# A change to a kernel

A Trainium2 kernel in Tile. Each change is traced through the code before it is run; then its result is given, and at the end why.

## The inputs

From the reference program:

~~~python
D_MODEL = 1024
BATCH = 1
SEQ = 512
DEPTH = 1
HEAD_DIM = 64
A_HEADS = 8
B_HEADS = 8
IDX_HEADS = 8
IDX_DIM = 64
DILATED_PATTERNS = ((128, 1), (512, 4), (2048, 16))
TOPK_MAX = 256
D_A = A_HEADS * HEAD_DIM
D_B = B_HEADS * HEAD_DIM
D_FF = ((8 * D_MODEL + 767) // 768) * 256
ROPE_THETA = 10000.0
RMS_EPS = 1e-6
BLOCK = 128
ATTN_SCALE = HEAD_DIM ** -0.5
IDX_SCALE = (IDX_DIM ** -0.5) * (IDX_HEADS ** -0.5)
IN_SPLITS = (D_A, D_A, D_A, D_B, HEAD_DIM, HEAD_DIM, IDX_HEADS * IDX_DIM, IDX_DIM, IDX_HEADS, D_MODEL, D_MODEL)
IN_OFFSETS = tuple(int(o) for o in np.cumsum(IN_SPLITS)[:-1])
D_IN = int(sum(IN_SPLITS))
kernel_name = 'hybrid_dilated_dsa_gated_block'
_drawn_inputs = setup_inputs
def setup_inputs(seed: int = 0) -> dict:
    key = jax.random.key(seed)
    ks = jax.random.split(key, 12)
    f32 = jnp.float32
    def dense(k, shape, fan_in):
        return jax.random.normal(k, shape, f32) * fan_in ** -0.5
    def gain(k, shape):
        return 1.0 + 0.02 * jax.random.normal(k, shape, f32)
    return {
        'x': jax.random.normal(ks[0], (BATCH, SEQ, D_MODEL), f32),
        'norm_mix': gain(ks[1], (DEPTH, D_MODEL)),
        'w_in': dense(ks[2], (DEPTH, D_MODEL, D_IN), D_MODEL),
        'w_up_a': dense(ks[3], (DEPTH, D_A, D_MODEL), D_A),
        'w_up_b': dense(ks[4], (DEPTH, D_B, D_MODEL), D_B),
        'w_out': dense(ks[5], (DEPTH, D_MODEL, D_MODEL), D_MODEL),
        'norm_ffn': gain(ks[6], (DEPTH, D_MODEL)),
        'w_gate': dense(ks[7], (DEPTH, D_MODEL, D_FF), D_MODEL),
        'w_up': dense(ks[8], (DEPTH, D_MODEL, D_FF), D_MODEL),
        'w_down': dense(ks[9], (DEPTH, D_FF, D_MODEL), D_FF),
        'norm_final': gain(ks[10], (D_MODEL,)),
    }
def setup_inputs(seed=0):
    import zlib
    import numpy as np
    out = dict(_drawn_inputs(seed))
    spreads = {}
    factors = {'norm_mix': 4.492, 'norm_ffn': 3.75, 'norm_final': 2.921}
    for name, (base, spread) in spreads.items():
        noise = np.random.default_rng([zlib.crc32(name.encode()), seed]).standard_normal(out[name].shape)
        drawn = base * np.exp(spread * noise) if base else spread * noise
        out[name] = __import__('jax').numpy.asarray(drawn.astype(out[name].dtype))
    for name, factor in factors.items():
        out[name] = (out[name] * factor).astype(out[name].dtype)
    return out
~~~

## The kernel

This version passes the check below.

~~~python
import math
from contextlib import ExitStack, contextmanager
import numpy as np
import concourse.bass as bass
import concourse.tile as tile
from concourse import mybir
from concourse._compat import with_exitstack
from concourse.masks import make_identity
F32 = mybir.dt.float32
F32R = mybir.dt.float32r
AF = mybir.ActivationFunctionType
ALU = mybir.AluOpType
P = 128
T = 512
D = 1024
KT = D // P
NB = T // P
HD = 64
NH = 8
DFF = 2816
NF = DFF // P
D_IN = 4808
TOPK = 128
EPS = 1e-6
NEG = -1.0e30
LOWEST = -3.0e38
ATTN_SCALE = HD ** -0.5
IDX_SCALE = (64 ** -0.5) * (8 ** -0.5)
QA, KA, VA, QB, KB, VB, QI, KI, WI, GA, GB = (
    0, 512, 1024, 1536, 2048, 2112, 2176, 2688, 2752, 2760, 3784)
@with_exitstack
def hybrid_block(ctx: ExitStack, tc: tile.TileContext, x, norm_mix, w_in, w_up_a, w_up_b, w_out,
                 norm_ffn, w_gate, w_up, w_down, norm_final, c_rope, c_mask, out):
    nc = tc.nc
    x2 = x.rearrange("b t d -> (b t) d")
    out2 = out.rearrange("b t d -> (b t) d")
    win, wua, wub, wo = w_in[0], w_up_a[0], w_up_b[0], w_out[0]
    wg, wu, wd = w_gate[0], w_up[0], w_down[0]
    const = ctx.enter_context(tc.tile_pool(name="const", bufs=1))
    wp = ctx.enter_context(tc.tile_pool(name="wp", bufs=1))
    kp = ctx.enter_context(tc.tile_pool(name="kp", bufs=1))
    small = ctx.enter_context(tc.tile_pool(name="small", bufs=4))
    levels = {}
    @contextmanager
    def level(n):
        saved = tc.cur_priority
        tc.cur_priority = levels.get(n, 1000000 * n)
        try:
            yield
        finally:
            levels[n] = tc.cur_priority
            tc.cur_priority = saved
    def k2(dt=F32, name="k2"):
        return kp.tile([P, 512], dt, tag="k2", bufs=K2, name=name)
    K2, RAW, WB = 48, 5, 8
    ident = const.tile([P, P], F32, name="ident")
    make_identity(nc, ident)
    xs = []
    tc.cur_priority = 1000000
    def load_x(b):
        halves = []
        for h in range(2):
            t = k2(name=f"x_{b}_{h}")
            nc.sync.dma_start(t, x2[b * P:(b + 1) * P, h * 512:(h + 1) * 512])
            halves.append(t)
        return halves
    WMAX = 512
    cnt = [0]
    def chunk(src, cols, kts=KT, per=2):
        res = []
        n = sum(c for _, c in cols)
        sv = src.rearrange("(k p) c -> p k c", p=P)
        for k0 in range(0, kts, per):
            a = min(per, kts - k0)
            raw = wp.tile([P, WMAX], F32, tag="raw", bufs=RAW, name="raw")[:, :a * n].rearrange("p (a c) -> p a c", a=a)
            o = 0
            for c0, cn in cols:
                nc.sync.dma_start(raw[:, :, o:o + cn], sv[:, k0:k0 + a, c0:c0 + cn])
                o += cn
            hi = wp.tile([P, WMAX], F32R, tag="whi", bufs=WB, name="whi")[:, :a * n].rearrange("p (a c) -> p a c", a=a)
            lo = wp.tile([P, WMAX], F32R, tag="wlo", bufs=WB, name="wlo")[:, :a * n].rearrange("p (a c) -> p a c", a=a)
            nc.scalar.activation(hi, raw, AF.Copy)
            cnt[0] += 1
            eng = nc.gpsimd if cnt[0] % 2 == 0 else nc.vector
            eng.tensor_tensor(lo, raw, hi.bitcast(F32), op=ALU.subtract)
            for j in range(a):
                res.append((hi[:, j], lo[:, j]))
        return res
    def mm3(o, l, r, start, stop):
        nc.tensor.matmul(o, l[0], r[0], start=start, stop=False)
        nc.tensor.matmul(o, l[0], r[1], start=False, stop=False)
        nc.tensor.matmul(o, l[1], r[0], start=False, stop=stop)
    ps_stack = ExitStack()
    ps = ps_stack.enter_context(tc.tile_pool(name="ps", bufs=1, space=bass.MemoryType.PSUM))
    def acc(name="acc"):
        return ps.tile([P, 512], F32, tag="acc", bufs=2, name=name)
    def trp(name="tr"):
        return ps.tile([P, 512], F32, tag="tr", bufs=2, name=name)
    def sps(name="s"):
        return ps.tile([P, 512], F32, tag="s", bufs=3, name=name)
    gs = const.tile([16, P], F32, name="gs")
    nc.sync.dma_start(gs[0:8, :], norm_mix.rearrange("o (k p) -> (o k) p", p=P))
    nc.sync.dma_start(gs[8:16, :], norm_ffn.rearrange("o (k p) -> (o k) p", p=P))
    xs.append(load_x(0))
    W_I1 = chunk(win, [(QI, 256)])
    for b in range(1, NB):
        xs.append(load_x(b))
    rope = const.tile([P, NB, 2, HD], F32, name="rope")
    nc.sync.dma_start(rope, c_rope)
    gp = trp("gp")
    nc.tensor.transpose(gp[:, :16], gs, ident[:16, :16])
    gT = const.tile([P, 16], F32, name="gT")
    nc.vector.tensor_copy(gT, gp[:, :16])
    def rstd_of(ss, n, name):
        v = small.tile([P, n], F32, name=f"{name}_v")
        nc.vector.tensor_scalar(v, ss, 1.0 / D, EPS, op0=ALU.mult, op1=ALU.add)
        s = small.tile([P, n], F32, name=f"{name}_s")
        nc.scalar.activation(s, v, AF.Sqrt)
        r = const.tile([P, n], F32, name=f"{name}_r")
        nc.vector.reciprocal(r, s)
        t = small.tile([P, n], F32, name=f"{name}_t")
        for _ in range(2):
            nc.vector.tensor_tensor(t, r, r, op=ALU.mult)
            nc.vector.tensor_tensor(t, t, v, op=ALU.mult)
            nc.vector.tensor_scalar(t, t, -0.5, 1.5, op0=ALU.mult, op1=ALU.add)
            nc.vector.tensor_tensor(r, r, t, op=ALU.mult)
        return r
    def row_bcast(r, name, alloc=trp):
        p_ = alloc("rb")
        for b in range(NB):
            nc.tensor.transpose(p_[:, b * P:(b + 1) * P], r[:, b:b + 1].to_broadcast([P, P]), ident)
        t = k2(name=name)
        nc.vector.tensor_copy(t, p_)
        return t
    hT = [(k2(F32R, f"hTh{k}"), k2(F32R, f"hTl{k}")) for k in range(KT)]
    ss1 = const.tile([P, NB], F32, name="ss1")
    ssh = const.tile([P, NB, 2], F32, name="ssh")
    for b in range(NB):
        for kk in range(0, KT, 4):
            p_ = trp("xT")
            for j in range(4):
                k = kk + j
                nc.tensor.transpose(p_[:, j * P:(j + 1) * P], xs[b][k // 4][:, (k % 4) * P:(k % 4 + 1) * P], ident)
            for j in range(4):
                k = kk + j
                hi, lo = hT[k]
                nc.scalar.activation(hi[:, b * P:(b + 1) * P], p_[:, j * P:(j + 1) * P], AF.Copy, scale=gT[:, k:k + 1])
                nc.vector.scalar_tensor_tensor(lo[:, b * P:(b + 1) * P], p_[:, j * P:(j + 1) * P], gT[:, k:k + 1],
                                               hi[:, b * P:(b + 1) * P].bitcast(F32), op0=ALU.mult, op1=ALU.subtract)
        for h in range(2):
            jk = k2(name="junk")
            nc.scalar.activation(jk, xs[b][h], AF.Square, accum_out=ssh[:, b, h:h + 1])
    nc.vector.tensor_tensor(ss1, ssh[:, :, 0], ssh[:, :, 1], op=ALU.add)
    rs1 = rstd_of(ss1, NB, "rs1")
    def proj(W, n, b):
        p_ = acc("proj")
        for k in range(KT):
            hi, lo = hT[k]
            mm3(p_[:, :n], (hi[:, b * P:(b + 1) * P], lo[:, b * P:(b + 1) * P]), W[k], k == 0, k == KT - 1)
        return p_
    def rope_to(z, src, nh, b):
        r = rs1[:, b:b + 1]
        s3 = src.rearrange("p (h d) -> p h d", d=HD)
        t1 = k2(name="t1")[:, :nh * HD]
        t2 = k2(name="t2")[:, :nh * HD]
        t13 = t1.rearrange("p (h d) -> p h d", d=HD)
        t23 = t2.rearrange("p (h d) -> p h d", d=HD)
        C = rope[:, b, 0, :].unsqueeze(1).to_broadcast([P, nh, HD])
        Sn = rope[:, b, 1, 0:32].unsqueeze(1).to_broadcast([P, nh, 32])
        Sp = rope[:, b, 1, 32:64].unsqueeze(1).to_broadcast([P, nh, 32])
        nc.vector.scalar_tensor_tensor(t13, s3, r, C, op0=ALU.mult, op1=ALU.mult)
        nc.vector.scalar_tensor_tensor(t23[:, :, 0:32], s3[:, :, 32:64], r, Sn, op0=ALU.mult, op1=ALU.mult)
        nc.vector.scalar_tensor_tensor(t23[:, :, 32:64], s3[:, :, 0:32], r, Sp, op0=ALU.mult, op1=ALU.mult)
        nc.gpsimd.tensor_tensor(z, t1, t2, op=ALU.add)
    def heads_T(zs, slot, name):
        p_ = trp(name)
        for b in range(NB):
            nc.tensor.transpose(p_[:, b * P:(b + 1) * P], zs[b][:, slot * P:(slot + 1) * P], ident)
        hi, lo = k2(F32R, name + "h"), k2(F32R, name + "l")
        nc.scalar.activation(hi, p_, AF.Copy)
        nc.vector.tensor_tensor(lo, p_, hi.bitcast(F32), op=ALU.subtract)
        return hi, lo
    def mqa_proj(base, W1, extra, name):
        z1 = [k2(name=f"z1{name}{b}")[:, :256] for b in range(NB)]
        z2 = [k2(name=f"z2{name}{b}")[:, :384] for b in range(NB)]
        for b in range(NB):
            p_ = proj(W1, 256, b)
            rope_to(z1[b], p_[:, :256], 4, b)
        n2 = 328 if extra == "wi" else 384
        W2 = chunk(win, [(base + 256, n2)], per=1)
        for b in range(NB):
            p_ = proj(W2, n2, b)
            rope_to(z2[b][:, :320], p_[:, :320], 5, b)
            nc.gpsimd.tensor_copy(z2[b][:, 320:384], z2[b][:, 256:320])
            if extra == "wi":
                nc.vector.tensor_scalar(wis[:, b, :], p_[:, 320:328], rs1[:, b:b + 1], IDX_SCALE, op0=ALU.mult, op1=ALU.mult)
            else:
                nc.scalar.activation(vb_h[:, b, 64:128], p_[:, 320:384], AF.Copy, scale=rs1[:, b:b + 1])
                nc.vector.scalar_tensor_tensor(vb_l[:, b, 64:128], p_[:, 320:384], rs1[:, b:b + 1],
                                               vb_h[:, b, 64:128].bitcast(F32), op0=ALU.mult, op1=ALU.subtract)
        if extra == "wi":
            project_va(0)
        return [heads_T(z2, 2, f"{name}k"), heads_T(z1, 0, f"{name}0"), heads_T(z1, 1, f"{name}1"),
                heads_T(z2, 0, f"{name}2"), heads_T(z2, 1, f"{name}3")]
    at_stack = ExitStack()
    ap = at_stack.enter_context(tc.tile_pool(name="ap", bufs=1))
    va_h = [ap.tile([P, NB, 192], F32R, tag="vah", bufs=4, name=f"vah{p}") for p in range(4)]
    va_l = [ap.tile([P, NB, 192], F32R, tag="val", bufs=4, name=f"val{p}") for p in range(4)]
    for t in va_h + va_l:
        nc.gpsimd.memset(t[:, :, 64:128].bitcast(F32), 0.0)
    def project_va(c, between=None):
        W = chunk(win, [(VA + 256 * c, 256)])
        for b in range(NB):
            p_ = proj(W, 256, b)
            for pp in range(2):
                src = p_[:, pp * P:(pp + 1) * P].rearrange("p (s d) -> p s d", s=2)
                vh = va_h[2 * c + pp][:, b].rearrange("p (s d) -> p s d", s=3)[:, 0:3:2]
                vl = va_l[2 * c + pp][:, b].rearrange("p (s d) -> p s d", s=3)[:, 0:3:2]
                nc.scalar.activation(vh, src, AF.Copy, scale=rs1[:, b:b + 1])
                nc.vector.scalar_tensor_tensor(vl, src, rs1[:, b:b + 1], vh.bitcast(F32), op0=ALU.mult, op1=ALU.subtract)
            if between:
                between()
    wis = const.tile([P, NB, 8], F32, name="wis")
    idxT = mqa_proj(QI, W_I1, "wi", "idx")
    def qk(o, q, k, half, b, w):
        r = slice(half * 64, half * 64 + 64)
        qs = slice(b * P, (b + 1) * P)
        return [(o[:, :w], q[0][r, qs], k[0][r, :w]), (o[:, :w], q[0][r, qs], k[1][r, :w]),
                (o[:, :w], q[1][r, qs], k[0][r, :w])]
    def qk_pair(q, k, b, w, name):
        sa, sb = sps(name), sps(name)
        A, B = qk(sa, q, k, 0, b, w), qk(sb, q, k, 1, b, w)
        for i in range(3):
            for (o, l, r) in (A[i], B[i]):
                nc.tensor.matmul(o, l, r, start=i == 0, stop=i == 2)
        return sa, sb
    score = {}
    for b in (3, 2, 1):
        w = (b + 1) * P
        sc = k2(name=f"score{b}")
        score[b] = sc
        for hp in range(4):
            for s, p_ in enumerate(qk_pair(idxT[1 + hp], idxT[0], b, w, "dots")):
                h = 2 * hp + s
                rl = k2(name="relu")
                nc.scalar.activation(rl[:, :w], p_[:, :w], AF.Relu)
                if h == 0:
                    nc.vector.tensor_scalar(sc[:, :w], rl[:, :w], wis[:, b, h:h + 1], None, op0=ALU.mult)
                else:
                    nc.vector.scalar_tensor_tensor(sc[:, :w], rl[:, :w], wis[:, b, h:h + 1], sc[:, :w], op0=ALU.mult, op1=ALU.add)
        nc.gpsimd.affine_select(out=sc[:, b * P:w], in_=sc[:, b * P:w], compare_op=ALU.is_ge, fill=LOWEST, base=0,
                                pattern=[[-1, P]], channel_multiplier=1)
    zero = const.tile([P, P], F32, name="zero")
    nc.gpsimd.memset(zero, 0.0)
    maskb = {0: const.tile([P, P], F32, name="maskb0")}
    nc.gpsimd.affine_select(out=maskb[0], in_=zero, compare_op=ALU.is_ge, fill=NEG, base=0,
                            pattern=[[-1, P]], channel_multiplier=1)
    top, cur = {}, {}
    for b in (3, 2, 1):
        top[b] = const.tile([P, TOPK], F32, name=f"top{b}")
        cur[b] = k2(name=f"cur{b}")
    def topk_rounds(r0, r1):
        for r in range(r0, r1):
            for b in (3, 2, 1):
                w = (b + 1) * P
                src = score[b] if r == 0 else cur[b]
                nc.vector.max(top[b][:, 8 * r:8 * r + 8], src[:, :w])
            if r < TOPK // 8 - 1:
                for b in (3, 2, 1):
                    w = (b + 1) * P
                    src = score[b] if r == 0 else cur[b]
                    nc.vector.match_replace(cur[b][:, :w], top[b][:, 8 * r:8 * r + 8], src[:, :w], LOWEST)
    steps = [0]
    def topk_step(n=1):
        topk_rounds(steps[0], min(steps[0] + n, TOPK // 8))
        steps[0] += n
    def topk_mask(b):
        w = (b + 1) * P
        thr = top[b][:, TOPK - 1:TOPK]
        need = small.tile([P, 1], F32, name="need")
        e0 = k2(name="e0")[:, :TOPK]
        nc.vector.tensor_scalar(e0, top[b], thr, None, op0=ALU.is_equal, op1=ALU.add, accum_out=need)
        eq = k2(name="eq")[:, :w]
        nc.vector.tensor_scalar(eq, score[b][:, :w], thr, None, op0=ALU.is_equal)
        cs = cur[b][:, :w]
        nc.vector.tensor_tensor_scan(cs, eq, eq, 0.0, op0=ALU.add, op1=ALU.bypass)
        nc.vector.scalar_tensor_tensor(eq, cs, need, eq, op0=ALU.is_le, op1=ALU.mult)
        nc.vector.scalar_tensor_tensor(eq, score[b][:, :w], thr, eq, op0=ALU.is_gt, op1=ALU.add)
        nc.vector.tensor_scalar(score[b][:, :w], eq, 1.0, -NEG, op0=ALU.subtract, op1=ALU.mult)
        maskb[b] = score[b]
    PTW = 3 * 384 + 512
    def pt_view(t, j0, n, c0, c):
        v = bass.AP(tensor=t.tensor, offset=t.offset + j0 * 384 + c0, ap=[t.ap[0], [384, n], [1, c]])
        return v
    def attn_pair(q, k, mask, vh, vl, name):
        PT = [(ap.tile([P, PTW], F32R, tag="pth", bufs=2, name=f"pth{name}"),
               ap.tile([P, PTW], F32R, tag="ptl", bufs=2, name=f"ptl{name}")) for _ in range(2)]
        for b in (3, 2, 1, 0):
            w = (b + 1) * P
            for s, p_ in enumerate(qk_pair(q, k, b, w, "sc")):
                sm = ap.tile([P, 512], F32, tag="sm", bufs=4, name="sm")[:, :w]
                st = small.tile([P, 3], F32, name="st", bufs=8)
                nc.vector.tensor_tensor_reduce(sm, p_[:, :w], mask(b), -ATTN_SCALE, 3.0e38, ALU.add, ALU.min, st[:, 0:1])
                nc.scalar.activation(sm, sm, AF.Exp, bias=st[:, 0:1], scale=-1.0, accum_out=st[:, 1:2])
                nc.vector.reciprocal(st[:, 2:3], st[:, 1:2])
                nc.gpsimd.tensor_scalar(sm, sm, st[:, 2:3], 1.0, op0=ALU.mult, op1=ALU.mult)
                t_ = trp("pT")
                for j in range(b + 1):
                    nc.tensor.transpose(t_[:, j * P:(j + 1) * P], sm[:, j * P:(j + 1) * P], ident)
                oh = pt_view(PT[s][0], 0, b + 1, b * P, P)
                ol = pt_view(PT[s][1], 0, b + 1, b * P, P)
                t3 = t_[:, :w].rearrange("p (j c) -> p j c", c=P)
                nc.scalar.activation(oh, t3, AF.Copy)
                nc.vector.tensor_tensor(ol, t3, oh.bitcast(F32), op=ALU.subtract)
        y = ps.tile([P, 512], F32, tag="y", bufs=1, name="y")
        n = 0
        for j in range(NB):
            for s in range(2):
                o = y[:, j * P:]
                r = tuple(t[:, j * 512:j * 384 + 512] for t in PT[s])
                mm3(o, (vh(j, s), vl(j, s)), r, n == 0, n == 7)
                n += 1
        yh, yl = k2(F32R, name + "yh"), k2(F32R, name + "yl")
        nc.scalar.activation(yh, y, AF.Copy)
        nc.vector.tensor_tensor(yl, y, yh.bitcast(F32), op=ALU.subtract)
        return yh, yl
    yA, yB = [], []
    def projA(pr, between=None):
        W = chunk(win, [(QA + P * pr, P), (KA + P * pr, P)])
        zs = [k2(name=f"zA{b}")[:, :256] for b in range(NB)]
        for b in range(NB):
            p_ = proj(W, 256, b)
            rope_to(zs[b], p_[:, :256], 4, b)
            if between:
                between()
        return heads_T(zs, 0, f"qA{pr}"), heads_T(zs, 1, f"kA{pr}")
    def gates(base, c, store, between=None):
        W = chunk(win, [(base + c * 256, 256)])
        for m in range(2):
            p_ = acc("gate")
            for k in range(KT):
                l = (W[k][0][:, m * P:(m + 1) * P], W[k][1][:, m * P:(m + 1) * P])
                mm3(p_, l, hT[k], k == 0, k == KT - 1)
            t = k2(name="gate")
            nc.vector.tensor_tensor(t, p_, rb1, op=ALU.mult)
            nc.scalar.activation(t, t, AF.Tanh, scale=0.5)
            store.append(t)
            if between:
                between()
    mA, mB, mT = [], [], []
    rb1 = row_bcast(rs1, "rb1")
    lc = const.tile([P, 512], F32, name="lc")
    nc.sync.dma_start(lc, c_mask)
    project_va(1, topk_step)
    qkA = projA(0)
    for pr in range(4):
        cur_qk = qkA
        if pr < 3:
            with level(3):
                gates(GA, pr, mA, topk_step)
                qkA = projA(pr + 1)
                topk_step()
        with level(2):
            yA.append(attn_pair(cur_qk[0], cur_qk[1],
                                lambda b: lc[:, (3 - b) * P:],
                                lambda j, s, pr=pr: va_h[pr][:, j, s * 64:s * 64 + P],
                                lambda j, s, pr=pr: va_l[pr][:, j, s * 64:s * 64 + P], f"A{pr}"))
    vb_h = ap.tile([P, NB, 192], F32R, tag="vah", bufs=4, name="vbh")
    vb_l = ap.tile([P, NB, 192], F32R, tag="val", bufs=4, name="vbl")
    for t in (vb_h, vb_l):
        nc.gpsimd.memset(t[:, :, 0:64].bitcast(F32), 0.0)
        nc.gpsimd.memset(t[:, :, 128:192].bitcast(F32), 0.0)
    with level(3):
        topk_step(16)
        bT = mqa_proj(QB, chunk(win, [(QB, 256)]), "vb", "b")
        for b in (3, 2, 1):
            topk_mask(b)
    def up_tile(W, y, m, p_):
        for k in range(4):
            l = (W[k][0][:, m * P:(m + 1) * P], W[k][1][:, m * P:(m + 1) * P])
            mm3(p_, l, y[k], k == 0, k == 3)
        return p_
    def ups(wup, y, c, gate):
        U = chunk(wup, [(c * 256, 256)], kts=4)
        for m in range(2):
            t = gate[2 * c + m]
            u_ = up_tile(U, y, m, acc("up"))
            nc.vector.scalar_tensor_tensor(t, t, 1.0, u_, op0=ALU.add, op1=ALU.mult)
    for pr in range(4):
        with level(6):
            if pr == 0:
                gates(GA, 3, mA)
            ups(wua, yA, pr, mA)
            gates(GB, pr, mB)
        with level(5):
            yB.append(attn_pair(bT[1 + pr], bT[0], lambda b: maskb[b][:, :(b + 1) * P],
                                lambda j, s: vb_h[:, j, 64 - s * 64:192 - s * 64],
                                lambda j, s: vb_l[:, j, 64 - s * 64:192 - s * 64], f"B{pr}"))
    at_stack.close()
    ps_stack.close()
    tc.cur_priority = 8000000
    ps2 = ctx.enter_context(tc.tile_pool(name="ps2", bufs=8, space=bass.MemoryType.PSUM))
    fp = ctx.enter_context(tc.tile_pool(name="fp", bufs=1))
    def acc(name="o"):
        return ps2.tile([P, 512], F32, tag="o", bufs=7, name=name)
    def acc8(name):
        return ps2.tile([P, 512], F32, tag="o8", bufs=1, name=name)
    x1 = [load_x(b) for b in range(NB)]
    for c in range(4):
        U = chunk(wub, [(c * 256, 256)], kts=4)
        for j in range(2):
            m = 2 * c + j
            u_ = up_tile(U, yB, j, acc("up"))
            t = mB[m]
            nc.vector.scalar_tensor_tensor(t, t, 1.0, u_, op0=ALU.add, op1=ALU.mult)
            nc.vector.tensor_tensor(t, t, mA[m], op=ALU.add)
            hi, lo = k2(F32R, f"mh{m}"), k2(F32R, f"ml{m}")
            nc.scalar.activation(hi, t, AF.Copy)
            nc.vector.tensor_tensor(lo, t, hi.bitcast(F32), op=ALU.subtract)
            mT.append((hi, lo))
    ssh2 = const.tile([P, NB, 2], F32, name="ssh2")
    h2 = []
    for h in range(2):
        W = chunk(wo, [(512 * h, 512)], per=1)
        po = [acc("x1") for b in range(NB)]
        for k in range(KT):
            for b in range(NB):
                mm3(po[b], (mT[k][0][:, b * P:(b + 1) * P], mT[k][1][:, b * P:(b + 1) * P]), W[k], k == 0, k == KT - 1)
        for b in range(NB):
            nc.vector.scalar_tensor_tensor(x1[b][h], po[b], 0.5, x1[b][h], op0=ALU.mult, op1=ALU.add)
        for k in range(4 * h, 4 * h + 4):
            t_ = acc("x1T")
            for b in range(NB):
                nc.tensor.transpose(t_[:, b * P:(b + 1) * P], x1[b][h][:, (k % 4) * P:(k % 4 + 1) * P], ident)
            hi, lo = k2(F32R, f"h2h{k}"), k2(F32R, f"h2l{k}")
            nc.scalar.activation(hi, t_, AF.Copy, scale=gT[:, 8 + k:9 + k])
            nc.vector.scalar_tensor_tensor(lo, t_, gT[:, 8 + k:9 + k], hi.bitcast(F32), op0=ALU.mult, op1=ALU.subtract)
            h2.append((hi, lo))
        for b in range(NB):
            jk = k2(name="junk")
            nc.scalar.activation(jk, x1[b][h], AF.Square, accum_out=ssh2[:, b, h:h + 1])
    ss2 = const.tile([P, NB], F32, name="ss2")
    nc.vector.tensor_tensor(ss2, ssh2[:, :, 0], ssh2[:, :, 1], op=ALU.add)
    rs2 = rstd_of(ss2, NB, "rs2")
    rb2 = row_bcast(rs2, "rb2", acc8)
    gF = fp.tile([P, D], F32, name="gF")
    actT = []
    for f in range(0, NF, 2):
        G = []
        W = chunk(wg, [(f * P, 256)])
        for j in range(2):
            p_ = acc("g")
            for k in range(KT):
                mm3(p_, (W[k][0][:, j * P:(j + 1) * P], W[k][1][:, j * P:(j + 1) * P]), h2[k], k == 0, k == KT - 1)
            g = fp.tile([P, 512], F32, tag="g", bufs=3, name="g")
            nc.vector.tensor_tensor(g, p_, rb2, op=ALU.mult)
            nc.scalar.activation(g, g, AF.Silu)
            G.append(g)
        W = chunk(wu, [(f * P, 256)])
        for j in range(2):
            p_ = acc("u")
            for k in range(KT):
                mm3(p_, (W[k][0][:, j * P:(j + 1) * P], W[k][1][:, j * P:(j + 1) * P]), h2[k], k == 0, k == KT - 1)
            u = fp.tile([P, 512], F32, tag="u", bufs=2, name="u")
            nc.vector.tensor_tensor(u, p_, rb2, op=ALU.mult)
            nc.vector.tensor_tensor(u, u, G[j], op=ALU.mult)
            if f < 8:
                hi, lo = fp.tile([P, 512], F32R, name=f"ah{f + j}"), fp.tile([P, 512], F32R, name=f"al{f + j}")
            else:
                hi, lo = k2(F32R, f"ah{f + j}"), k2(F32R, f"al{f + j}")
            nc.scalar.activation(hi, u, AF.Copy)
            nc.vector.tensor_tensor(lo, u, hi.bitcast(F32), op=ALU.subtract)
            actT.append((hi, lo))
    nc.sync.dma_start(gF, bass.AP(tensor=norm_final.tensor, offset=norm_final.offset, ap=[[0, P], [1, D]]))
    po = {(b, h): (acc8 if (b, h) == (0, 0) else acc)(f"o{b}{h}") for b in range(NB) for h in range(2)}
    LAST = 4
    W = {}
    for f in range(NF):
        for h in range(2):
            W[f, h] = chunk(wd[f * P:(f + 1) * P], [(512 * h, 512)], kts=1, per=1)[0]
        if f < NF - LAST:
            for b in range(NB):
                for h in range(2):
                    mm3(po[b, h], (actT[f][0][:, b * P:(b + 1) * P], actT[f][1][:, b * P:(b + 1) * P]), W[f, h], f == 0, False)
    for b in range(NB):
        ss = small.tile([P, 2], F32, name="ss3")
        for h in range(2):
            for f in range(NF - LAST, NF):
                mm3(po[b, h], (actT[f][0][:, b * P:(b + 1) * P], actT[f][1][:, b * P:(b + 1) * P]), W[f, h], False, f == NF - 1)
            o = x1[b][h]
            nc.vector.tensor_tensor(o, po[b, h], o, op=ALU.add)
            jk = fp.tile([P, 512], F32, tag="g", bufs=3, name="jk")
            nc.scalar.activation(jk, o, AF.Square, accum_out=ss[:, h:h + 1])
            nc.gpsimd.tensor_tensor(o, o, gF[:, h * 512:(h + 1) * 512], op=ALU.mult)
        ss3 = small.tile([P, 1], F32, name="ss3s")
        nc.vector.tensor_tensor(ss3, ss[:, 0:1], ss[:, 1:2], op=ALU.add)
        rs3 = rstd_of(ss3, 1, f"rs3_{b}")
        nc.vector.tensor_scalar(x1[b][0], x1[b][0], rs3, None, op0=ALU.mult)
        nc.sync.dma_start(out2[b * P:(b + 1) * P, 0:512], x1[b][0])
        nc.scalar.activation(x1[b][1], x1[b][1], AF.Copy, scale=rs3)
        nc.sync.dma_start(out2[b * P:(b + 1) * P, 512:1024], x1[b][1])
def _constants():
    half = HD // 2
    inv = (10000.0 ** (-np.arange(half) / half)).astype(np.float32)
    ang = np.arange(T, dtype=np.float32)[:, None] * inv[None, :]
    c, s = np.cos(ang.astype(np.float64)), np.sin(ang.astype(np.float64))
    tab = np.stack([np.concatenate([c, c], 1), np.concatenate([-s, s], 1)], 1).astype(np.float32)
    tab = np.ascontiguousarray(tab.reshape(NB, P, 2, HD).transpose(1, 0, 2, 3))
    d = 384 + np.arange(P)[:, None] - np.arange(512)[None, :]
    n = (d <= 128).astype(int) + (d % 4 == 0) + (d % 16 == 0)
    n[d < 0] = 0
    mask = np.where(n > 0, np.log(np.maximum(n, 1)) / ATTN_SCALE, NEG).astype(np.float32)
    return tab, mask
_INS = ['x', 'norm_mix', 'w_in', 'w_up_a', 'w_up_b', 'w_out', 'norm_ffn', 'w_gate', 'w_up', 'w_down', 'norm_final']
_OUTS = [((1, 512, 1024), 'float32')]
def kernel(**inputs):
    import concourse.bacc as _bacc
    from concourse.bass_utils import run_bass_kernel_spmd as _run
    nc = _bacc.Bacc("TRN2", target_bir_lowering=False, num_devices=1)
    arrays, args = {}, []
    c_rope, c_mask = _constants()
    given = {name: np.ascontiguousarray(inputs[name]) for name in _INS}
    given.update(c_rope=c_rope, c_mask=c_mask)
    for name, a in given.items():
        arrays[f"in_{name}"] = a
        args.append(nc.dram_tensor(f"in_{name}", a.shape, mybir.dt.from_np(a.dtype), kind="ExternalInput").ap())
    for i, (shape, dtype) in enumerate(_OUTS):
        args.append(nc.dram_tensor(f"out_{i}", shape, mybir.dt.from_np(np.dtype(dtype)), kind="ExternalOutput").ap())
    with tile.TileContext(nc) as tc:
        hybrid_block(tc, *args)
    r = _run(nc, [arrays], core_ids=[0])
    return r.results[0]["out_0"]
~~~

## The check

Each version is built for the chip and then run in the instruction-level simulator with its race detector on. The run must end, and the outputs must be finite and agree with the reference within bounds. A version can fail by a data race, a semaphore race, a deadlock, NaN or inf, wrong values, a read of memory that it has not written, or a refusal by the build. The simulator fills memory that was never written with NaN and refuses most reads of bytes that still belong to an earlier tile. Tile gives a tile its slot at its first write; tiles of one tag take their slots in the order in which the code first writes them, while other ready work may be reordered; a deadlock over slots is found when the kernel is built.

## Change 1, to the kernel above

~~~diff
--- before.py
+++ after.py
@@ -37,9 +37,11 @@
     win, wua, wub, wo = w_in[0], w_up_a[0], w_up_b[0], w_out[0]
     wg, wu, wd = w_gate[0], w_up[0], w_down[0]
     const = ctx.enter_context(tc.tile_pool(name="const", bufs=1))
-    wp = ctx.enter_context(tc.tile_pool(name="wp", bufs=1))
     kp = ctx.enter_context(tc.tile_pool(name="kp", bufs=1))
     small = ctx.enter_context(tc.tile_pool(name="small", bufs=4))
+    at_stack = ExitStack()
+    wp = at_stack.enter_context(tc.tile_pool(name="wp", bufs=1))
+    ap = at_stack.enter_context(tc.tile_pool(name="ap", bufs=1))
     levels = {}
     @contextmanager
     def level(n):
@@ -52,9 +54,15 @@
             tc.cur_priority = saved
     def k2(dt=F32, name="k2"):
         return kp.tile([P, 512], dt, tag="k2", bufs=K2, name=name)
-    K2, RAW, WB = 48, 5, 8
+    K2 = 48
+    RAW, WB = 5, 8
+    RAW2, WB2 = 5, 8
+    NFP = 10
+    TKL = 4
     ident = const.tile([P, P], F32, name="ident")
     make_identity(nc, ident)
+    warm = const.tile([P, 1], F32, name="warm")
+    nc.scalar.activation(warm, ident[:, 0:1], AF.Sqrt)
     xs = []
     tc.cur_priority = 1000000
     def load_x(b):
@@ -66,7 +74,7 @@
         return halves
     WMAX = 512
     cnt = [0]
-    def chunk(src, cols, kts=KT, per=2):
+    def chunk(src, cols, kts=KT, per=2, pool_lo=(0, 1)):
         res = []
         n = sum(c for _, c in cols)
         sv = src.rearrange("(k p) c -> p k c", p=P)
@@ -81,7 +89,7 @@
             lo = wp.tile([P, WMAX], F32R, tag="wlo", bufs=WB, name="wlo")[:, :a * n].rearrange("p (a c) -> p a c", a=a)
             nc.scalar.activation(hi, raw, AF.Copy)
             cnt[0] += 1
-            eng = nc.gpsimd if cnt[0] % 2 == 0 else nc.vector
+            eng = nc.gpsimd if pool_lo[cnt[0] % len(pool_lo)] else nc.vector
             eng.tensor_tensor(lo, raw, hi.bitcast(F32), op=ALU.subtract)
             for j in range(a):
                 res.append((hi[:, j], lo[:, j]))
@@ -102,7 +110,7 @@
     nc.sync.dma_start(gs[0:8, :], norm_mix.rearrange("o (k p) -> (o k) p", p=P))
     nc.sync.dma_start(gs[8:16, :], norm_ffn.rearrange("o (k p) -> (o k) p", p=P))
     xs.append(load_x(0))
-    W_I1 = chunk(win, [(QI, 256)])
+    W_I1 = chunk(win, [(QI, 256)], pool_lo=(0,))
     for b in range(1, NB):
         xs.append(load_x(b))
     rope = const.tile([P, NB, 2, HD], F32, name="rope")
@@ -111,33 +119,35 @@
     nc.tensor.transpose(gp[:, :16], gs, ident[:16, :16])
     gT = const.tile([P, 16], F32, name="gT")
     nc.vector.tensor_copy(gT, gp[:, :16])
-    def rstd_of(ss, n, name):
-        v = small.tile([P, n], F32, name=f"{name}_v")
+    def rstd_of(ss, n, name, r=None):
+        v = small.tile([P, n], F32, tag="rstd_v", name=f"{name}_v")
         nc.vector.tensor_scalar(v, ss, 1.0 / D, EPS, op0=ALU.mult, op1=ALU.add)
-        s = small.tile([P, n], F32, name=f"{name}_s")
+        s = small.tile([P, n], F32, tag="rstd_s", name=f"{name}_s")
         nc.scalar.activation(s, v, AF.Sqrt)
-        r = const.tile([P, n], F32, name=f"{name}_r")
-        nc.vector.reciprocal(r, s)
-        t = small.tile([P, n], F32, name=f"{name}_t")
-        for _ in range(2):
-            nc.vector.tensor_tensor(t, r, r, op=ALU.mult)
-            nc.vector.tensor_tensor(t, t, v, op=ALU.mult)
+        r = const.tile([P, n], F32, name=f"{name}_r") if r is None else r
+        nc.vector.reciprocal(s, s)
+        t = small.tile([P, n], F32, tag="rstd_t", name=f"{name}_t")
+        for i in range(2):
+            if n == 1:
+                nc.vector.scalar_tensor_tensor(t, s, v, s, op0=ALU.mult, op1=ALU.mult)
+            else:
+                nc.vector.tensor_tensor(t, s, s, op=ALU.mult)
+                nc.vector.tensor_tensor(t, t, v, op=ALU.mult)
             nc.vector.tensor_scalar(t, t, -0.5, 1.5, op0=ALU.mult, op1=ALU.add)
-            nc.vector.tensor_tensor(r, r, t, op=ALU.mult)
+            nc.vector.tensor_tensor(r if i else s, s, t, op=ALU.mult)
         return r
-    def row_bcast(r, name, alloc=trp):
+    def row_bcast(r, name, alloc=trp, pool=None):
         p_ = alloc("rb")
         for b in range(NB):
             nc.tensor.transpose(p_[:, b * P:(b + 1) * P], r[:, b:b + 1].to_broadcast([P, P]), ident)
-        t = k2(name=name)
+        t = pool.tile([P, 512], F32, name=name) if pool else k2(name=name)
         nc.vector.tensor_copy(t, p_)
         return t
     hT = [(k2(F32R, f"hTh{k}"), k2(F32R, f"hTl{k}")) for k in range(KT)]
-    ss1 = const.tile([P, NB], F32, name="ss1")
-    ssh = const.tile([P, NB, 2], F32, name="ssh")
-    for b in range(NB):
+    rs1 = const.tile([P, NB], F32, name="rs1")
+    def load_hT(b):
         for kk in range(0, KT, 4):
-            p_ = trp("xT")
+            p_ = sps("xT")
             for j in range(4):
                 k = kk + j
                 nc.tensor.transpose(p_[:, j * P:(j + 1) * P], xs[b][k // 4][:, (k % 4) * P:(k % 4 + 1) * P], ident)
@@ -147,11 +157,13 @@
                 nc.scalar.activation(hi[:, b * P:(b + 1) * P], p_[:, j * P:(j + 1) * P], AF.Copy, scale=gT[:, k:k + 1])
                 nc.vector.scalar_tensor_tensor(lo[:, b * P:(b + 1) * P], p_[:, j * P:(j + 1) * P], gT[:, k:k + 1],
                                                hi[:, b * P:(b + 1) * P].bitcast(F32), op0=ALU.mult, op1=ALU.subtract)
+        ssh = small.tile([P, 2], F32, name="ssh")
         for h in range(2):
             jk = k2(name="junk")
-            nc.scalar.activation(jk, xs[b][h], AF.Square, accum_out=ssh[:, b, h:h + 1])
-    nc.vector.tensor_tensor(ss1, ssh[:, :, 0], ssh[:, :, 1], op=ALU.add)
-    rs1 = rstd_of(ss1, NB, "rs1")
+            nc.scalar.activation(jk, xs[b][h], AF.Square, accum_out=ssh[:, h:h + 1])
+        ss = small.tile([P, 1], F32, name="ss1")
+        nc.vector.tensor_tensor(ss, ssh[:, 0:1], ssh[:, 1:2], op=ALU.add)
+        rstd_of(ss, 1, f"rs1{b}", rs1[:, b:b + 1])
     def proj(W, n, b):
         p_ = acc("proj")
         for k in range(KT):
@@ -184,6 +196,8 @@
         z1 = [k2(name=f"z1{name}{b}")[:, :256] for b in range(NB)]
         z2 = [k2(name=f"z2{name}{b}")[:, :384] for b in range(NB)]
         for b in range(NB):
+            if extra == "wi":
+                load_hT(b)
             p_ = proj(W1, 256, b)
             rope_to(z1[b], p_[:, :256], 4, b)
         n2 = 328 if extra == "wi" else 384
@@ -202,8 +216,6 @@
             project_va(0)
         return [heads_T(z2, 2, f"{name}k"), heads_T(z1, 0, f"{name}0"), heads_T(z1, 1, f"{name}1"),
                 heads_T(z2, 0, f"{name}2"), heads_T(z2, 1, f"{name}3")]
-    at_stack = ExitStack()
-    ap = at_stack.enter_context(tc.tile_pool(name="ap", bufs=1))
     va_h = [ap.tile([P, NB, 192], F32R, tag="vah", bufs=4, name=f"vah{p}") for p in range(4)]
     va_l = [ap.tile([P, NB, 192], F32R, tag="val", bufs=4, name=f"val{p}") for p in range(4)]
     for t in va_h + va_l:
@@ -272,7 +284,8 @@
                     nc.vector.match_replace(cur[b][:, :w], top[b][:, 8 * r:8 * r + 8], src[:, :w], LOWEST)
     steps = [0]
     def topk_step(n=1):
-        topk_rounds(steps[0], min(steps[0] + n, TOPK // 8))
+        with level(TKL):
+            topk_rounds(steps[0], min(steps[0] + n, TOPK // 8))
         steps[0] += n
     def topk_mask(b):
         w = (b + 1) * P
@@ -351,15 +364,16 @@
     rb1 = row_bcast(rs1, "rb1")
     lc = const.tile([P, 512], F32, name="lc")
     nc.sync.dma_start(lc, c_mask)
-    project_va(1, topk_step)
+    topk_rounds(0, 1)
+    steps[0] = 1
+    project_va(1)
     qkA = projA(0)
     for pr in range(4):
         cur_qk = qkA
         if pr < 3:
             with level(3):
-                gates(GA, pr, mA, topk_step)
+                gates(GA, pr, mA)
                 qkA = projA(pr + 1)
-                topk_step()
         with level(2):
             yA.append(attn_pair(cur_qk[0], cur_qk[1],
                                 lambda b: lc[:, (3 - b) * P:],
@@ -373,6 +387,7 @@
     with level(3):
         topk_step(16)
         bT = mqa_proj(QB, chunk(win, [(QB, 256)]), "vb", "b")
+    with level(TKL):
         for b in (3, 2, 1):
             topk_mask(b)
     def up_tile(W, y, m, p_):
@@ -400,7 +415,9 @@
     ps_stack.close()
     tc.cur_priority = 8000000
     ps2 = ctx.enter_context(tc.tile_pool(name="ps2", bufs=8, space=bass.MemoryType.PSUM))
+    wp = ctx.enter_context(tc.tile_pool(name="wp2", bufs=1))
     fp = ctx.enter_context(tc.tile_pool(name="fp", bufs=1))
+    RAW, WB = RAW2, WB2
     def acc(name="o"):
         return ps2.tile([P, 512], F32, tag="o", bufs=7, name=name)
     def acc8(name):
@@ -442,7 +459,7 @@
     ss2 = const.tile([P, NB], F32, name="ss2")
     nc.vector.tensor_tensor(ss2, ssh2[:, :, 0], ssh2[:, :, 1], op=ALU.add)
     rs2 = rstd_of(ss2, NB, "rs2")
-    rb2 = row_bcast(rs2, "rb2", acc8)
+    rb2 = row_bcast(rs2, "rb2", acc8, fp)
     gF = fp.tile([P, D], F32, name="gF")
     actT = []
     for f in range(0, NF, 2):
@@ -464,7 +481,7 @@
             u = fp.tile([P, 512], F32, tag="u", bufs=2, name="u")
             nc.vector.tensor_tensor(u, p_, rb2, op=ALU.mult)
             nc.vector.tensor_tensor(u, u, G[j], op=ALU.mult)
-            if f < 8:
+            if f < NFP:
                 hi, lo = fp.tile([P, 512], F32R, name=f"ah{f + j}"), fp.tile([P, 512], F32R, name=f"al{f + j}")
             else:
                 hi, lo = k2(F32R, f"ah{f + j}"), k2(F32R, f"al{f + j}")
~~~

### Trace

**Step 1. The hunks in order.**
- Pools: `wp` and `ap` are now entered through `at_stack`, after `kp` and `small` and before `ps`.
- Names `RAW2, WB2, NFP, TKL` are added, along with tile `warm` and a Sqrt on `ident[:, 0:1]`.
- `chunk` gets `pool_lo`, which picks the engine for `lo`.
- `rstd_of`: shared tags `rstd_v/s/t`, optional destination `r`, in-place reciprocal.
- `row_bcast`: optional pool.
- The norm and transpose loop becomes `load_hT(b)`, using PSUM tag `s` instead of `tr`, with per-block `ssh`, `ss1` and a column of `rs1`.
- `mqa_proj` calls `load_hT(b)` for the index pass.
- Top-k: round 0 comes early, the remaining rounds are traced at level 4, and the masks move to level 4.
- Phase 2: new pool `wp2`, `rb2` in `fp`, and `NFP` 10 instead of 8.

**Step 2. Names and closures.** Does `chunk` still see valid values in phase 2? It reads `wp`, `RAW` and `WB` as closure variables of `hybrid_block`. `wp = ctx.enter_context(... "wp2")` and `RAW, WB = RAW2, WB2` rebind them before the first phase-2 chunk (`wub`). `fp` exists before `row_bcast(rs2, "rb2", acc8, fp)`. `load_hT` uses `sps`, `xs`, `gT` and `hT`, all bound before `mqa_proj(QI, ...)`.

**Step 3. SBUF in phase 1, bytes per partition.** `const`: 512+32+512+2048+64+32+128+512+512+1536+2048+32+32+32+128 = 8160. `kp`: 48×2048 = 98304. `small`: three rstd tags 384, `ssh`, `ss1`, `need`, `ss3`, `ss3s` 128 each = 640, `st` 256, total 1280. `wp`: 21×2048 = 43008. `ap`: 8×3072 + 4×6656 + 4×2048 = 24576+26624+8192 = 59392. The sum is 210144. The Trainium skill gives about 208 KiB usable, so about 2,700 bytes remain. The earlier version had separate rstd names for each call (18 names × 4 × 32 = 2304 against 384), so this total is smaller than the one that built.

**Step 4. SBUF in phase 2.** `fp`: `gF` 4096, `g` 6144, `u` 4096, `rb2` 2048, and ten pairs `ah/al` for f = 0..9, 40960, total 57344. Adding 8160+98304+1280+43008 gives 208096, below phase 1.

**Step 5. Pool order.** `at_stack.close()` frees `ap` and then `wp`, the two topmost SBUF pools, so SBUF nesting holds. `ps` was opened after `at_stack` and closes after it, which is crossed nesting, though `ps` lies in another memory. The builder's rule for crossed pools in different spaces is not printed. This stays a residual risk, not a finding.

**Step 6. `rstd_of` values.** For n = 1: `s = 1/sqrt(v)`, then `t = (s*v)*s`, `t = 1.5-0.5t`. At i=0, `s = s*t`; at i=1, `r = s*t`. That is the same Newton pair as before. For n = 4 it uses `t = s*s`, then `t*v`. The scalar `v` is `[P, 1]` fp32, and all operands are in SBUF starting at partition 0. Every column of `rs1` is written: `rs1[:, b:b+1]` for b = 0..3, before `rope_to(z1[b], ...)` of that b and before `row_bcast(rs1, ...)`.

**Step 7. `load_hT` inside the projection.** b=0 writes columns 0..127 of all 16 `hT` tiles, and `proj(W1, 256, 0)` reads exactly those. b=3 does the same for 384..511. `project_va` and `W2` come after b=3. Could PSUM starve? Tag `s` has 3 slots and takes 8 `xT` tiles, each freed by its activations and subtractions, with no dependence on a later `s` tile. Banks: acc 2, tr 2, s 3, y 1 = 8.

**Step 8. `k2` slots early.** xs 8 + hT 16 + z1 4 + z2 4 + t1, t2, junk is about 35 of 48. At pr=2 of attention A: hT 16, score 3, cur 3, rb1 1, mA 6, yA 4, present q/k 4, zA 4, next q/k 4 = 45. Both fit.

**Step 9. `k2` slots around B.** After yA is complete: 16+3+3+1+6+8 = 37, with z1 and z2 giving 45. `bk` makes 47, and `b0` would make 49. Is that a deadlock? The transposes of `heads_T(z1, 1)` need only the second `tr` slot; once they run, z1's four slots are freed and `b0`'s lo proceeds. With bT complete: 37+10 = 47, and `e0` takes the 48th. `eq` follows once `e0` is done, since `e0` has no later reader. `score[3]` then replaces it and `cur[3]` is freed.

**Step 10. Level 4.** Does moving masks to level 4 invert something? Code order for `k2` is bT, then e0/eq, then `gate` and `yB` at levels 6 and 5. The priority order 3, 4, 5, 6 agrees. Rounds: `topk_rounds(0, 1)` is followed by `steps[0] = 1`, then `topk_step(16)` runs 1 to min(17, 16) = 16. All sixteen rounds occur once; round 0 writes `cur` before round 1 reads it, and round 15 omits the replace. `topk_mask` is traced afterwards, so its reads of `top` and its overwrite of `cur` depend on them.

**Step 11. `k2` during attention B.** hT 16, score 3, bT 10, rb1 1, mA 8, yA 8, mB 2 = 48 before yB0. All of pair 0's score matmuls precede `yh`, freeing `bT[1]`. For GB1, pair 1's scores free `bT[2]`. yB1 needs `bT[3]`: pair 2's scores can run because pair 1's y matmuls already released the PT tiles, and they use tag `s`. For GB2, pair 3's scores free `bT[4]`; they need PT slots freed by pair 2's y matmuls, which have the `y` bank once yB1 leaves. The chain progresses.

**Step 12. `k2` in phase 2.** x1 8 + h2 16 + twelve pairs in `k2` for f = 10..21, 24, equals 48 exactly, without `rb2`. Earlier, mT 16 + x1 8 + mA, mB, yB 24 peaks at 48 with mA and mB freed as m advances. No cycle.

**Step 13. Weight tiles and `warm`.** `pool_lo=(0,)` gives index `cnt % 1` = 0, so VectorE; `(0, 1)` alternates with GpSimd, whose operands `raw`, `hi`, `lo` are all SBUF. `wp2` bytes overlay old `wp` bytes; the released tiles' accessors order the first `raw` DMA, and none of those accessors needs a phase-2 tile. `warm` reads 0 and 1 from the finished identity, giving finite roots, and nothing reads it.

**Step 14. Weighing.** No fault follows from the printed lines. The riskiest new access is the reuse of `at_stack` bytes by `wp2`, closed by `at_stack.close()` standing before the new pool and by Tile's release dependencies. The tightest count, 48 `k2` slots, closes by early release of z1 and bT. The crossed SBUF/PSUM pool closing remains the main doubt. The forecast is that the version should pass.

Verdict before the run: it passes the check (chance of passing: 86 in 100).

### Result

The version passed the check.

## Why change 1 passed

A near version deadlocked:

~~~text
DeadlockException: Deadlock detected!
Tile z1b1_2824 (needed by I-2892, InstTensorTensor from kernel.py::174) is waiting for a slot of tag 'k2' of pool 'kp' (bufs=40); all of that tag's slots are held by A0yh_1759, A0yl_1760, A1yh_2188, A1yl_2189, A2yh_2617, A2yl_2618, A3yh_2774, A3yl_2775, cur1_986, cur2_984, cur3_982, gate_1383, gate_1417, gate_1812, gate_1846, gate_2241, gate_2275, hTh0_124, hTh1_126, hTh2_128, hTh3_130, hTh4_132, hTh5_134, hTh6_136, hTh7_138, hTl0_125, hTl1_127, hTl2_129, hTl3_131, hTl4_133, hTl5_135, hTl6_137, hTl7_139, rb1_992, score1_915, score2_855, score3_795, t1_2887, t2_2888, z1b0_2823.
[cut]
~~~

From that version to this one (the hunks that bear on the fault; 15 others are left out):

~~~diff
--- before.py
+++ after.py
@@ -53,7 +55,13 @@
     def k2(dt=F32, name="k2"):
         return kp.tile([P, 512], dt, tag="k2", bufs=K2, name=name)
-    K2, RAW, WB = 40, 5, 12
+    K2 = 48
+    RAW, WB = 5, 8
+    RAW2, WB2 = 5, 8
+    NFP = 10
+    TKL = 4
     ident = const.tile([P, P], F32, name="ident")
     make_identity(nc, ident)
+    warm = const.tile([P, 1], F32, name="warm")
+    nc.scalar.activation(warm, ident[:, 0:1], AF.Sqrt)
     xs = []
     tc.cur_priority = 1000000
~~~

The place where the near version stuck is tag `k2` in `mqa_proj(QB, ...)`. Tiles still held there are `hT` 16, `score` 3, `cur` 3, `rb1` 1, six gates and `yA` 8, which is 37. `topk_mask`, the last reader of `cur` and `score`'s old values, comes later in code. The projection adds `z1` 4 and `z2` 4, plus `t1` and `t2` in `rope_to`: 47. `K2 = 48` leaves one slot.

The near version had `K2, RAW, WB = 40, 5, 12`. Its message lists the same 37 tiles plus `t1_2887`, `t2_2888` and `z1b0_2823`, exactly 40, with `z1b1_2824` waiting. The two temporaries are freed only by the `nc.gpsimd.tensor_tensor(z, t1, t2, ...)` that needs `z1b1`, and `z1b0` is not read until `heads_T`. That closes the cycle. The slot rule comes from the message and the stated build rules.

Lowering `WB` from 12 to 8 pays for it: 40+29 and 48+21 are both 69 tiles of 2048 bytes. Change 1 rewrites this line but keeps 48 and 8.

After that, `bk` fills 47 and `b0`'s second tile would be the 49th. The `z1` slot-1 transposes need only the second `tr` buffer, so they run and free `z1`.

On a chip. No chip run of this version is shown, and a pass in the simulator leaves that open.

The trace in hindsight. The forecast was right. Step 9 decided it: its 37, 45 and the 49th tile recount correctly. It omits `t1` and `t2`, which lift the 45 to 47, still within 48.

Step 10, "The priority order 3, 4, 5, 6 agrees", is false: in code the level-6 `gate` tiles are first written before the level-5 `yB` pair. Step 11's slot chain is what keeps this safe.

Step 12, "peaks at 48 with mA and mB freed", is false: `x1` 8, `yB` 8, `mA` and `mB` 16 and the first `mT` pair give at most 34, and each pair then replaces a freed `mA[m]` and `mB[m]`.

Step 5 rested on an unprinted builder rule. The pass settles that the crossed closing of `at_stack` and `ps_stack` builds. The space total of 210144 bytes recounts and also built.

To carry over. When a slot count or the pools around it are changed, count at each multi-tile projection every tile of the tag whose last reader comes later in code, and add the temporaries that the waiting instruction itself reads.
